# A change to a kernel

A Trainium2 kernel in raw Bass. Each change is traced through the code before it is run; then its result is given, and at the end why.

## The inputs

From the reference program:

~~~python
D_MODEL = 1024
BATCH = 1
SEQ = 256
DEPTH = 1
HEAD_DIM = 64
BRANCH_WIDTH = D_MODEL // 2
N_BRANCH = 3
CONV_WIDTH = BRANCH_WIDTH
CONV_K = 3
FOX_HEADS = BRANCH_WIDTH // HEAD_DIM
SWA_HEADS = BRANCH_WIDTH // HEAD_DIM
SWA_KV_HEADS = 2
SWA_GROUP = SWA_HEADS // SWA_KV_HEADS
WINDOW = 128
BLOCK = 128
N_BUCKETS = 32
MAX_DISTANCE = WINDOW
MEM_LEN = 256
X_HEADS = 4
X_HEAD_DIM = D_MODEL // X_HEADS
_FF_RAW = -(-8 * D_MODEL // 3)
D_FF = -(-_FF_RAW // 256) * 256
IN_COLS = (3 * CONV_WIDTH + 3 * FOX_HEADS * HEAD_DIM + FOX_HEADS
           + (SWA_HEADS + 2 * SWA_KV_HEADS) * HEAD_DIM + N_BRANCH * D_MODEL)
RMS_EPS = 1e-6
NEG_INF = -1e30
HG_HEADS = 8
HG_KEY_DIM = 128
HG_VAL_DIM = D_MODEL // HG_HEADS
HG_KEY = HG_HEADS * HG_KEY_DIM
HG_VAL = HG_HEADS * HG_VAL_DIM
HG_CHUNK = 64
SG_GROUPS = 8
SG_GROUP_DIM = 64
SG_WIDTH = SG_GROUPS * SG_GROUP_DIM
SG_CHUNK = 128
FFN_HIDDEN = ((8 * D_MODEL // 3 + 255) // 256) * 256
PLE_DIM = 256
EPS = 1e-6
def setup_inputs(seed=0):
    out = dict(first_inputs(seed))
    for name, value in second_inputs(seed + 1).items():
        if name != "x":
            out[name + "_2"] = value
    return out
def setup_inputs(seed=0):
    import zlib
    import numpy as np
    out = dict(_drawn_inputs(seed))
    spreads = {}
    factors = {'sink': 7.578,
     'xattn_norm_g': 4.187,
     'mem_norm_g': 2.726,
     'hg_norm_2': 2.713,
     'sg_ln_g_2': 2.677,
     'sg_ln_b_2': 5.68}
    for name, (base, spread) in spreads.items():
        noise = np.random.default_rng([zlib.crc32(name.encode()), seed]).standard_normal(out[name].shape)
        drawn = base * np.exp(spread * noise) if base else spread * noise
        out[name] = jnp.asarray(drawn.astype(out[name].dtype))
    for name, factor in factors.items():
        out[name] = (out[name] * factor).astype(out[name].dtype)
    return out
~~~

## The kernel

This version passes the check below. Parts that the changes do not touch are left out, as marked.

~~~python
import numpy as np
import concourse.bass as bass
from concourse import mybir
F32 = mybir.dt.float32
F32R = mybir.dt.float32r
U8 = mybir.dt.uint8
ALU = mybir.AluOpType
ACT = mybir.ActivationFunctionType
X_AXIS = mybir.AxisListType.X
P = 128
T = 256
EPS = 1e-6
# ... lines 13 to 28 left out
def constants():
    i = np.arange(P)
    ident = np.eye(P, dtype=np.float32)
# ... lines 32 to 54 left out
class Signal:
    def __init__(self, nc, name):
        self.sem, self.n, self.at = nc.alloc_semaphore(name), 0, {}
        self.counted = False
    def up(self, what):
        self.n += 1
        assert self.at.get(what, self.n) == self.n, what
        self.at[what] = self.n
        return self.sem, 1
    def on(self, what):
        return self.sem, self.at[what] if self.counted else 1
    def restart(self):
        self.n, self.counted = 0, True
class Count:
    def then_inc(self, *_):
        return self
# ... lines 71 to 75 left out
def build(nc, d, out):
    def at(name, shape, dt, kb):
        return nc.alloc_sbuf_tensor_at(name, shape, dt, offset=BASE + int(kb * KB))
# ... lines 79 to 86 left out
    HA = pair("ha", 8, 72)
    GC = at("gc", [P, P], F32, 88)
    ident = at("ident", [P, P], F32, 88.5)
# ... lines 90 to 95 left out
    zero = sc[:, 0:1]
    epsc = sc[:, 1:2]
    eps4 = sc[:, 2:3]
    X = at("xres", [P, 8, T], F32, 96)
# ... lines 100 to 121 left out
    bias = at("bias", [P, 8, 256], F32, 128)
# ... lines 123 to 168 left out
    ho = at("ho", [P, 4, T], F32, 140)
    hs = at("hs", [P, 4, T], F32, 144)
    hr = at("hr", [P, 4, T], F32, 148)
    ML = pair("ml", 8, 104)
    mtmp = [at(f"mtmp{i}", [P, 4, T], F32, 128 + 4 * i) for i in range(2)]
# ... lines 174 to 181 stand in the diff
    sinkc = sc[:, 8:16]
    fb = sc[0:16, 16:17]
    sel = sc[0:16, 40:64]
    lbc = sc[:, 100:116]
    lbm = sc[:, 116:132]
# ... lines 187 to 191 left out
    banks = [nc.alloc_psum_tensor(f"ps{i}", [P, 1024], F32) for i in range(4)]
    Sb = [banks[2][:, 0:512], banks[2][:, 512:1024]]
    Tb, Ob = banks[3][:, 0:512], banks[3][:, 512:1024]
    scratch = nc.dram_tensor("rel_rows", [8, 16, 384], F32)
    scr = scratch.ap()
# ... lines 197 to 202 stand in the diff
        return R[:, :].unsqueeze(1).broadcast_to([P, nm, T])
    def g_col(name, k):
        return GC[:, G_AT[name] + k:G_AT[name] + k + 1]
    s_id, s_m, s_x = sem("ld_ident"), [sem("ld_mem0"), sem("ld_mem1")], [sem("ld_x0"), sem("ld_x1")]
    s_g0, s_g, s_rb, s_m3, s_sink, s_fb, s_mk = (sem(f"ld_{n}") for n in (
        "gain0", "gain", "relb", "m3", "sink", "fbias", "masks"))
    s_small, s_scr, s_bias, s_x2 = (sem(f"ld_{n}") for n in ("small", "rows", "bias", "x_again"))
    s_ws, s_bsb, s_lng, s_lnb, s_p, s_out = (sem(f"ld_{n}") for n in ("ws", "bsb", "lng", "lnb", "p", "out"))
# ... lines 211 to 215 left out
    unit_done, half_done = signal("pe_unit"), signal("pe_half")
    pe_turn, pe_sum, pe_score, pe_val = (signal(f"pe_{n}") for n in ("turn", "sum", "score", "value"))
    hi_done, a_split, a_evac, a_stat, a_soft, a_mix = (signal(f"act_{n}") for n in (
        "hi", "split", "evac", "stat", "soft", "mix"))
    lo_done, v_split, v_evac, v_stat, v_soft, v_mix = (signal(f"dve_{n}") for n in (
        "lo", "split", "evac", "stat", "soft", "mix"))
    p_mix = signal("pool_mix")
    units, U, loaded, fills, ring = [], {}, [], [0] * RAW, []
# ... lines 224 to 236 left out
        for k0 in range(0, nk_total, step):
# ... lines 238 to 243 left out
        for k0 in range(0, nk_total, 4):
# ... lines 245 to 257 left out
    for k0 in (0, 4):
        parts = []
        for kk in range(4):
# ... lines 261 to 322 left out
    def whole(name):
        return unit_done.on(("unit", U[name][-1][0]))
    def half(name, j):
        return half_done.on((name, 0)) if j == 0 else whole(name)
# ... lines 327 to 331 left out
    def sync(e):
        def fetch(n):
# ... lines 334 to 338 left out
            for where, src in parts:
                e.dma_start(where(raw[n % RAW][:, 0:nk * ncol]), src).then_inc(s_raw[n % RAW], 16)
# ... lines 341 to 346 left out
        e.dma_start(ident[:, :], d["c_big"][:, 0:128]).then_inc(s_id, 16)
# ... lines 348 to 365 left out
        for i, (u, _, _) in enumerate(U["fq"]):
# ... lines 367 to 372 left out
        for g in range(8):
            e.dma_start(bias[16 * g:16 * g + 16, :, :],
# ... lines 375 to 408 left out
        for k in range(2):
            fetch_for_pair(e, fetch, "wa", k)
        e.wait_ge(*v_split.on(("ao", 1, 1)))
        e.dma_start(p_tm[:, :, :], d["p_2"].rearrange("a b (t p) n -> p (a b t) n", p=P)).then_inc(s_p, 16)
        fetch_for("wo0", "wo1", "ple0", "wo2", "wo3")
# ... lines 414 to 424 stand in the diff
            fetch(U[f"{name}{i}"][k][0] + 2 + RAW)
    def tensor(e):
        def weights(n):
            parts, nk, ncol = units[n]
            _, h, l = slots(n)
            view = "p (k n) -> p k n"
            return h.rearrange(view, k=nk), l.rearrange(view, k=nk)
        def arrived(n):
            e.wait_ge(*lo_done.on(n))
        def unit(name, i, H, s, ready=None, free=None, K=8, nm=4, width=P, off=0):
            n, k0, nk = U[name][i]
            wh, wl = weights(n)
            hi_x, lo_x = H[0], H[1]
            ps = banks[s]
            if free is not None:
                e.wait_ge(*free)
            arrived(n)
            tiles = [(m, kk) for kk in range(nk) for m in range(nm)]
# ... lines 443 to 445 left out
            for at_, (m, kk) in enumerate(tiles):
                k = k0 + kk
                if ready is not None and ready(k) != last_wait and m == 0:
                    last_wait = ready(k)
                    e.wait_ge(*last_wait)
                for j, (a, b) in enumerate(((wh, hi_x), (wh, lo_x), (wl, hi_x))):
                    mm = e.matmul(ps[0:width, m * T:(m + 1) * T], a[:, kk, m * width:(m + 1) * width], b[:, off + k, :],
                                  start=k == 0 and j == 0 and m % 2 == 0, stop=k == K - 1 and j == 2,
                                  skip_group_check=True)
                if at_ == len(tiles) - 1:
                    mm.then_inc(*unit_done.up(("unit", n)))
                elif k == K - 1 and m == 1:
                    mm.then_inc(*half_done.up((name, 0)))
        def piece(name, H, s, ready=None, free=None, K=8, last=False):
            last_wait = None
            for n, k0, nk in U[name]:
                wh, wl = weights(n)
                if free is not None and k0 == 0:
                    e.wait_ge(*free)
# ... lines 465 to 468 left out
                for m, kk in tiles:
                    k = k0 + kk
                    if ready is not None and ready(k) != last_wait and m == 0:
                        last_wait = ready(k)
                        e.wait_ge(*last_wait)
                    c, at_ = slice(m * P, (m + 1) * P), 512 * m
                    e.matmul(banks[s][:, at_:at_ + 512], wh[:, kk, c], H[2][:, :, k, :], start=k == 0, stop=False,
                             skip_group_check=True)
                    mm = e.matmul(banks[s][:, at_ + T:at_ + 512], wl[:, kk, c], H[0][:, k, :], start=False,
                                  stop=k == K - 1, skip_group_check=True)
                    if last and m == 0 and k == K - 1:
                        mm.then_inc(*half_done.up((name, 0)))
                mm.then_inc(*unit_done.up(("unit", n)))
        def linear(name, H, s, ready=None, free=None, between=None, K=8, **kw):
            for i in range(len(U[name])):
                unit(name, i, H, s, ready, free if i == 0 else None, K, **kw)
                if between is not None:
                    between(i)
        def both(names, H, ss, ready=None, frees=(None, None), between=None, K=8, **kw):
# ... lines 488 to 492 left out
        def unit_tm(name, i, H, s, free=None, ncol=512):
            n, k0, nk = U[name][i]
            wh, wl = weights(n)
            if free is not None:
                e.wait_ge(*free)
# ... lines 498 to 504 left out
            mm.then_inc(*unit_done.up(("unit", n)))
        def turn(name, src, s, g, free):
            if free is not None:
                e.wait_ge(*free)
            for k in range(4):
                for t_ in range(2):
                    mm = e.transpose(banks[s][:, k * T + t_ * P:k * T + t_ * P + P],
                                     src[:, t_, (4 * g + k) * P:(4 * g + k + 1) * P], ident[:, :])
                if k % 2:
                    mm.then_inc(*pe_turn.up((name, g, k // 2)))
        def rows_of(name, s, free):
            e.wait_ge(*free)
            for t_ in range(2):
                e.wait_ge(*v_stat.on(("diag", name, t_)))
                mm = e.matmul(banks[s][:, t_ * P:(t_ + 1) * P], ones[:, :], n_tm[:, 0, t_ * P:(t_ + 1) * P],
                              start=t_ == 0, stop=True, skip_group_check=True)
            mm.then_inc(*pe_sum.up(f"rows {name}"))
        def column_sums(name, buf, s, free, n, ready):
            e.wait_ge(*free)
            for k in range(n):
                if k % 2 == 0:
                    e.wait_ge(*ready(k // 2))
                mm = e.matmul(banks[s][:, 0:T], ones[:, :], buf[:, k, :], start=k == 0, stop=k == n - 1)
            mm.then_inc(*pe_sum.up(("sums", name)))
        def paired(names, H, ss, ready, frees):
            for i in range(2):
                e.wait_ge(*frees[i])
                arrived(U[names[i]][0][0])
            last_wait = None
            for k in range(8):
                if ready(k) != last_wait:
                    last_wait = ready(k)
                    e.wait_ge(*last_wait)
                for i in range(2):
                    n, _, _ = U[names[i]][0]
                    wh, wl = weights(n)
                    for m in range(2):
                        c, at_ = slice(m * P, (m + 1) * P), 512 * m
                        e.matmul(banks[ss[i]][:, at_:at_ + 512], wh[:, k, c], H[2][:, :, k, :], start=k == 0, stop=False,
                                 skip_group_check=True)
                        mm = e.matmul(banks[ss[i]][:, at_ + T:at_ + 512], wl[:, k, c], H[0][:, k, :], start=False,
                                      stop=k == 7, skip_group_check=True)
                    if k == 7:
                        mm.then_inc(*unit_done.up(("unit", n)))
        def sums_and_ple(name, s, free, i, ps, ready, ple_free):
            n, _, _ = U[f"ple{i}"][0]
# ... lines 551 to 561 stand in the diff
            e.wait_ge(*v_stat.on(("folded", name)))
            summed(0)
            summed(1)
            arrived(n)
            e.wait_ge(*ready)
            e.wait_ge(*ple_free)
            part(0)
            for k in (6, 7):
# ... lines 570 to 577 stand in the diff
                e.matmul(banks[3][:, 0:P], ones[:, :], ones[:, :], start=True, stop=True)
        e.wait_ge(*v_stat.on("constants"))
        keep_busy(8)
        e.wait_ge(s_g0, 32)
        e.wait_ge(s_id, 16)
        e.transpose(banks[3][:, 512:528], g_tm[0:16, :], ident[0:16, 0:16]).then_inc(*pe_turn.up("gains a"))
# ... lines 584 to 588 left out
        n, _, _ = U["fq"][0]
        wh, wl = weights(n)
        e.wait_ge(*a_split.on(("x", 0)))
        e.wait_ge(*hi_done.on(n))
        for j, (a, b) in enumerate(((wh, HA[0]), (wh, HA[1]), (wl, HA[0]))):
# ... lines 594 to 597 left out
            for k in range(2):
                for m in range(4):
                    mm = e.matmul(banks[0][:, m * T:(m + 1) * T], a[:, k, m * P:(m + 1) * P], b[:, k, :],
                                  start=k == 0 and j == 0 and m % 2 == 0, stop=False, skip_group_check=True)
        mm.then_inc(*unit_done.up(("unit", n)))
        e.wait_ge(s_x[1], 16)
        turn("x", x_tm, 2, 1, None)
        unit("fq", 1, HA, 0, x_ready)
# ... lines 606 to 608 left out
        unit("fq", 2, HA, 0, x_ready)
        rows_of("x", 3, v_stat.on("bt"))
        unit("fq", 3, HA, 0, x_ready)
        e.wait_ge(s_g, 16 * 11)
        e.wait_ge(*v_stat.on("gains a"))
        e.transpose(banks[3][:, 512:512 + G_N], g_tm[0:G_N, :], ident[0:G_N, 0:G_N]).then_inc(*pe_turn.up("gains b"))
        linear("fk", HA, 1, None, v_split.on(("x", 1)))
# ... lines 616 to 623 left out
        def scores(i):
# ... lines 625 to 633 left out
            if i == 0:
                e.wait_ge(*v_evac.on("fk"))
                e.wait_ge(*a_evac.on(("fv", 1)))
# ... lines 637 to 647 left out
            if w:
                mm = e.matmul(S[:, P:P + T], cA[b][:, P:T], cB[b][:, 0:T], start=False, stop=True,
                              skip_group_check=True)
            mm.then_inc(*pe_score.up(("attn", i)))
        def probs(i):
# ... lines 653 to 658 left out
            mm.then_inc(*pe_turn.up(("attn", i)))
        def values(i):
# ... lines 661 to 665 left out
            if i == 8:
                e.wait_ge(*a_evac.on(("sv", 1)))
            if i % 2 == 0 and i >= 2:
                e.wait_ge(*v_split.on(("y", i - 1)))
            e.matmul(Ob[row, 0:T], val[:, 0, c:c + 64], PT[i % 2][:, 0:T], start=True, stop=False,
                     skip_group_check=True)
            e.matmul(Ob[row, P:T], val[:, 1, c:c + 64], PT[i % 2][:, T:T + P], start=False, stop=True,
                     skip_group_check=True).then_inc(*pe_val.up(("attn", i)))
# ... lines 674 to 683 left out
        n, _, _ = U["skv"][0]
        wh, wl = weights(n)
        e.wait_ge(*v_evac.on("fg"))
        arrived(n)
        for k in range(8):
            for j, (a, b) in enumerate(((wh, HA[0]), (wh, HA[1]), (wl, HA[0]))):
                e.matmul(banks[0][:, 0:T], a[:, k, 0:P], b[:, k, :], start=k == 0 and j == 0, stop=k == 7 and j == 2,
                         skip_group_check=True)
        for t_ in range(2):
            for k in range(8):
                for j, (a, b) in enumerate(((wh, HA[0]), (wh, HA[1]), (wl, HA[0]))):
                    mm = e.matmul(banks[0][:, 512 + t_ * P:640 + t_ * P], b[:, k, t_ * P:(t_ + 1) * P],
                                  a[:, k, P:2 * P], start=k == 0 and j == 0, stop=k == 7 and j == 2,
                                  skip_group_check=True)
        mm.then_inc(*unit_done.up(("unit", n)))
        attention(1)
        linear("cc", HA, 1, None, v_evac.on("sq"), lambda i: attention(2 + i))
        e.wait_ge(*a_evac.on(("sv", 1)))
        linear("cu", HA, 0, None, v_evac.on("sk"), lambda i: attention(4 + i))
        linear("cb", HA, 1, None, v_evac.on("cc"), lambda i: attention(6 + i))
        for g in range(6):
            free = v_evac.on(("cu", "cb")[g]) if g < 2 else v_evac.on(f"gate{g - 2}")
# ... lines 706 to 787 left out
        def ffn(b, ss, ready, free_of, sums_bank, sums_free, name):
            for i in range(PIECES):
# ... lines 790 to 795 left out
                if b == "a" and i == 3:
# ... lines 797 to 800 left out
                    mm.then_inc(*pe_turn.up("ws"))
# ... lines 802 to 810 left out
        for i in range(4):
            free = (v_evac.on("ag9"), v_evac.on("au9"), v_stat.on(("ad", 0)), v_stat.on(("ad", 1)))[i]
# ... lines 813 to 833 left out
        def mix_values(i):
# ... lines 835 to 837 left out
            e.wait_ge(*a_evac.on((f"zi{i}", 1)))
            e.wait_ge(*(a_evac.on(("zv", 1)) if i == 0 else v_evac.on("bo")))
# ... lines 840 to 886 left out
        for m in range(4):
            for c in range(2):
                for u in range(2):
                    mm = e.matmul(banks[3][64 * u:64 * u + 64, m * T + c * P:m * T + c * P + P],
                                  zv[:, c, (2 * m + u) * 64:(2 * m + u) * 64 + 64], wsT[:, 2 * m + u, :], start=True,
                                  stop=True, skip_group_check=True)
        mm.then_inc(*pe_sum.up("spatial"))
        unit("fb1", 1, HA, 0)
        linear("zg1", HA, 1, None, a_mix.on(("sig", 1, 0)))
        linear("gb0", HA, 0, None, a_mix.on(("sig", 1, 1)), lambda i: mixer(1, 1 + i))
        linear("gb1", HA, 1, None, v_mix.on(("zg", 1)), lambda i: mixer(1, 3 + i))
        linear("wb0", BO, 0, lambda k: v_split.on("bo"), a_stat.on(("tanh", "gb0")), lambda i: mixer(1, 5), K=4)
        linear("wb1", BO, 1, None, a_stat.on(("tanh", "gb1")), lambda i: mixer(1, 6), K=4)
        linear("ga0", HA, 0, None, v_evac.on("wb0"), lambda i: mixer(1, 7 + i))
        linear("ga1", HA, 1, None, v_evac.on("wb1"), lambda i: mixer(1, 9 + i))
        def ao_ready(k):
            return v_split.on(("ao", k // 4, k % 4 // 2))
        unit("wa0", 0, AO, 0, ao_ready, a_stat.on(("tanh", "ga0")))
        mixer(1, 11)
        unit("wa1", 0, AO, 1, ao_ready, a_stat.on(("tanh", "ga1")))
        unit("wa0", 1, AO, 0, ao_ready)
        unit("wa1", 1, AO, 1, ao_ready)
# ... lines 909 to 912 left out
        for k in range(2):
            for t_ in range(2):
                mm = e.transpose(banks[0][:, k * T + t_ * P:k * T + t_ * P + P], p_tm[:, t_, k * P:(k + 1) * P],
                                 ident[:, :])
        mm.then_inc(*pe_turn.up("p"))
# ... lines 918 to 926 left out
        def x_ready_at(name):
            return lambda k: v_split.on((name, k if k < 2 else k // 2 + 1))
        ffn("b", (1, 3, 2, 0), x_ready_at("wo"), free_b, 0, a_evac.on(("pp", 0)), "ffn2")
        for i in range(4):
            free = (v_evac.on("bg9"), v_evac.on("bu9"), v_evac.on(("down", 0)), v_evac.on(("down", 1)))[i]
# ... lines 932 to 950 stand in the diff
        h = LEVEL[n]
        return a_mix.on(("am", i, n, w)) if h in (0, 64, 128) else v_mix.on(("am", i, n, w))
    def scalar(e):
        def hi(n):
            if n >= len(units):
                return
            r, h, _ = slots(n)
# ... lines 958 to 960 left out
            elif ring.index(n) >= SPLIT:
                e.wait_ge(*unit_done.on(("unit", ring[ring.index(n) - SPLIT])))
            e.activation(h, r, ACT.Copy).then_inc(*hi_done.up(n))
        def hi_for(*names):
            for name in names:
                for u, _, _ in U[name]:
                    hi(u + 2)
        def tables(name):
            e.preload_act_table_set(name)
        def scaled_hi(name, H_, g, src2, gain):
            for k in range(2):
                mm = e.activation(H_[0][:, 2 * g + k, :], src2(k), ACT.Copy, scale=gain(2 * g + k))
            mm.then_inc(*a_split.up((name, g)))
        def norm_hi(name, H_, gname, s, g, js=(0, 1)):
            for j in js:
                e.wait_ge(*pe_turn.on((name, g, j)))
                scaled_hi(name, H_, 2 * g + j, lambda k: banks[s][:, (2 * j + k) * T:(2 * j + k + 1) * T],
                          lambda c: g_col(gname, c))
        def rs_tm(name, src, col):
# ... lines 980 to 983 left out
            e.activation(sc[:, col:col + 2], sc[:, col:col + 2], ACT.Ln, bias=epsc,
                         scale=1.0 / 1024).then_inc(*a_stat.up(("ln", name)))
            e.wait_ge(*a_stat.on(("ln", name)))
            e.activation(sc[:, col:col + 2], sc[:, col:col + 2], ACT.Exp, bias=zero,
                         scale=-0.5).then_inc(*a_stat.up(("rs", name)))
        def evac_tm(name, s, dst, col=None):
            e.wait_ge(*whole(name))
            for t_ in range(2):
                e.activation(dst(t_), banks[s][:, t_ * 512:t_ * 512 + 512], ACT.Copy,
                             scale=1.0 if col is None else sc[:, col + t_:col + t_ + 1]).then_inc(*a_evac.up((name, t_)))
        def squares(name, src, buf, ready, scale_of=None):
            for g in range(4):
                e.wait_ge(*ready(g))
# ... lines 997 to 1002 left out
        def inverse_root(name, R, src, ready, scale=1.0 / 1024, bias=epsc):
            e.wait_ge(*ready)
            e.activation(R, src, ACT.Ln, bias=bias, scale=scale).then_inc(*a_stat.up(("ln", name)))
            e.wait_ge(*a_stat.on(("ln", name)))
            e.activation(R, R, ACT.Exp, bias=zero, scale=-0.5).then_inc(*a_stat.up(("r", name)))
# ... lines 1008 to 1027 left out
        e.wait_ge(*v_stat.on("lb zero"))
        e.activation(lbm, lbm, ACT.Exp, bias=zero).then_inc(*a_stat.up("lb"))
# ... lines 1030 to 1040 left out
        e.activation(cA[1][:, :], cA[1][:, :], ACT.Exp, bias=zero[0:16, :], scale=-1.0).then_inc(*a_stat.up("f exp"))
        e.wait_ge(*a_stat.on("f exp"))
        e.activation(cA[1][:, :], cA[1][:, :], ACT.Ln, bias=1.0).then_inc(*a_stat.up("f log"))
        def softmax(i):
# ... lines 1045 to 1047 left out
            if kind != "fox":
                e.activation(mx[:, 4:6], mx[:, 0:2], ACT.Exp, bias=sinkc[:, h:h + 1]).then_inc(*a_soft.up(("sink", i)))
# ... lines 1050 to 1052 left out
        def probs(i):
            e.wait_ge(*pe_turn.on(("attn", i)))
            if i >= 2:
                e.wait_ge(*pe_val.on(("attn", i - 2)))
            e.activation(PT[i % 2][:, :], Tb[:, 0:384], ACT.Copy).then_inc(*a_soft.up(("pt", i)))
        def y_hi(i):
# ... lines 1059 to 1063 left out
            e.activation(YH[:, y, :], Ob[:, 0:T], ACT.Copy).then_inc(*a_split.up(("y", i)))
# ... lines 1065 to 1072 left out
        e.wait_ge(*whole("skv"))
        for t_ in range(2):
            e.activation(sv[:, t_, :], banks[0][:, 512 + t_ * P:640 + t_ * P], ACT.Copy,
                         scale=sc[:, 22 + t_:23 + t_]).then_inc(*a_evac.up(("sv", t_)))
# ... lines 1077 to 1084 left out
        e.activation(YH[:, 0:4, :], cc[:, :, :], ACT.Copy).then_inc(*a_split.up("conv"))
        for i in range(6):
# ... lines 1087 to 1092 left out
            e.activation(gi, gi, ACT.Tanh, bias=zero, scale=0.5).then_inc(*a_stat.up(("gate", i)))
# ... lines 1094 to 1237 left out
        def mix_out(i):
            for j in range(2):
# ... lines 1240 to 1242 left out
                e.activation(hr[:, prs[j], :], hr[:, prs[j], :], ACT.Exp, bias=zero,
                             scale=-0.5).then_inc(*a_mix.up(("hr", i, j)))
# ... lines 1245 to 1248 left out
        def half_sigmoids(i, j):
            k_, g_ = ((kf, Pf), (kb, Pb))[j]
# ... lines 1251 to 1265 left out
        def half_logs(i, j):
            g_, l_, x_ = ((Pf, Qt[0], Xf), (Pb, Qt[1], Xb))[j]
# ... lines 1268 to 1306 left out
        for k, (u, _, _) in enumerate(U["zu"]):
            slot(u, 0, 2 + k)
        for t_ in range(2):
            e.activation(zv[:, t_, :], banks[3][:, t_ * 512:(t_ + 1) * 512], ACT.Gelu).then_inc(*a_evac.up(("zv", t_)))
        e.wait_ge(*whole("zu"))
        e.activation(zu[:, :, :], wide(banks[0][:, :]), ACT.Gelu).then_inc(*a_evac.up("zu"))
# ... lines 1313 to 1317 left out
        def tanh_zg(i):
            e.wait_ge(*whole(f"zg{i}"))
            if i:
                e.wait_ge(*v_mix.on(("q", 1)))
            e.activation(zt[:, :, :], wide(banks[1][:, :]), ACT.Tanh, bias=zero, scale=0.5).then_inc(
# ... lines 1323 to 1336 left out
        e.activation(var, var, ACT.Ln, bias=epsc).then_inc(*a_stat.up("zv ln"))
        e.wait_ge(*a_stat.on("zv ln"))
        e.activation(var, var, ACT.Exp, bias=zero, scale=-0.5).then_inc(*a_stat.up("zv r"))
# ... lines 1340 to 1353 left out
        e.activation(BO[0][:, :, :], bo[:, :, :], ACT.Copy).then_inc(*a_split.up("bo"))
        tanh_zg(1)
        def tanh_gate(name, gi, s):
            e.wait_ge(*whole(name))
            e.activation(gi, wide(banks[s][:, :]), ACT.Tanh, bias=zero, scale=0.5).then_inc(*a_stat.up(("tanh", name)))
# ... lines 1359 to 1365 left out
        for k, (u, _, _) in enumerate(U["ga0"]):
# ... lines 1367 to 1379 left out
        for i in range(2):
            for j in range(2):
                k0 = 4 * i + 2 * j
                e.wait_ge(*v_stat.on(("merged2", i, j)))
                e.activation(ML[0][:, k0:k0 + 2, :], mtmp[i][:, 2 * j:2 * j + 2, :], ACT.Copy,
                             scale=0.5).then_inc(*a_split.up(("ml", i, j)))
        def evac_pieces(name, square_name, piece, ss, before):
# ... lines 1387 to 1390 left out
            for g in range(3):
# ... lines 1392 to 1394 left out
                e.wait_ge(*whole(f"{piece}{g}"))
                e.activation(mix[:, 2 * g:2 * g + 2, :], split_sums(ss[g])[1], ACT.Copy).then_inc(*a_evac.up((name, g)))
            square(4)
            before(3)
            for m in range(2):
                e.wait_ge(*(half_done.on((f"{piece}3", 0)) if m == 0 else whole(f"{piece}3")))
                e.activation(mix[:, 6 + m, :], split_sums(ss[3])[1][:, m, :], ACT.Copy).then_inc(*a_evac.up((name, 3, m)))
            for m in range(2):
                square(6 + m, 1)
        def wo_before(g):
            if g == 0:
                hi_for("wo0", "wo1")
            elif g == 1:
                hi(U["ple0"][0][0] + 2)
                e.wait_ge(*pe_turn.on("p"))
                e.activation(PL[0][:, :, :], wide(banks[0][:, 0:512]), ACT.Copy).then_inc(*a_split.up("p"))
            else:
                hi_for(f"wo{g}")
        def bd_before(g):
            if g == 2:
                hi(U["ple1"][0][0] + 2)
            hi_for(f"bd{g}")
            if g == 0:
                tables("natural_log_exp_and_others")
        def add_normed(name, split_name, s, gain):
            inverse_root(name, Rm[:, :], banks[s][:, 0:T], pe_sum.on(("sums", name)))
            for g, (k, n) in enumerate(ROW_BLOCKS):
                e.wait_ge(*v_stat.on((split_name, g)))
                for k_ in range(k, k + n):
                    mm = e.activation(HA[0][:, k_, :], X[:, k_, :], ACT.Copy, scale=gain(k_))
# ... lines 1425 to 1431 stand in the diff
        ffn("b", "ffn2", lambda g: v_stat.on(("wo", g + 1)), 0, (1, 3, 2, 0))
        evac_pieces("down", "post ffn", "bd", (2, 0, 2, 0), bd_before)
# ... lines 1434 to 1455 stand in the diff
                hi(U[f"{name}{i}"][k][0] + 2)
    def vector(e):
        def lo(n):
            if n >= len(units):
                return
# ... lines 1461 to 1463 left out
        def lo_for(*names):
            for name in names:
                for u, _, _ in U[name]:
# ... lines 1467 to 1477 left out
        def split_lo(what, hi, lo_, src, scale=1.0):
            e.wait_ge(*a_split.on(what))
            if scale == 1.0:
                e.tensor_tensor(lo_, src, hi.bitcast(F32), ALU.subtract).then_inc(*v_split.up(what))
            else:
                e.scalar_tensor_tensor(out=lo_, in0=src, scalar=scale, in1=hi.bitcast(F32), op0=ALU.mult,
                                       op1=ALU.subtract).then_inc(*v_split.up(what))
        def diagonal(name, col):
            e.wait_ge(*a_stat.on(("rs", name)))
            for t_ in range(2):
                e.tensor_scalar(n_tm[:, 0, t_ * P:(t_ + 1) * P], ident[:, :], sc[:, col + t_:col + t_ + 1], None,
# ... lines 1489 to 1492 left out
        def evac(name, s, dst, R, scale=None, mark=True):
            e.wait_ge(*whole(name))
# ... lines 1495 to 1500 left out
        def fold(name, buf):
            e.wait_ge(*a_stat.on(("sq", name, 3)))
            e.tensor_tensor(buf[:, 0:4, :], buf[:, 0:4, :], buf[:, 4:8, :], ALU.add).then_inc(*v_stat.up(("fold4", name)))
            e.wait_ge(*v_stat.on(("fold4", name)))
            e.tensor_tensor(buf[:, 0:2, :], buf[:, 0:2, :], buf[:, 2:4, :], ALU.add).then_inc(*v_stat.up(("fold", name)))
# ... lines 1506 to 1509 left out
        e.wait_ge(*pe_turn.on("gains a"))
# ... lines 1511 to 1518 left out
        e.tensor_tensor(bt[:, :], banks[3][0:8, 0:384], small[0:8, 384:768], ALU.add).then_inc(*v_stat.up("bt"))
# ... lines 1520 to 1527 left out
        e.wait_ge(*pe_turn.on("gains b"))
# ... lines 1529 to 1531 left out
        e.tensor_tensor(lbm, gam, gam, ALU.subtract).then_inc(*v_stat.up("lb zero"))
# ... lines 1533 to 1542 left out
        e.tensor_scalar(omb, lbc, -1.0, 1.0, ALU.mult, ALU.add).then_inc(*v_stat.up("lb"))
# ... lines 1544 to 1549 left out
        e.wait_ge(*whole("fg"))
# ... lines 1551 to 1553 left out
        e.tensor_scalar(cA[0][:, :], cA[0][:, :], fb, None, ALU.add).then_inc(*v_stat.up("f logit"))
# ... lines 1555 to 1558 left out
        e.tensor_tensor_scan(cumc[:, :], cB[0][:, :], cA[1][:, :], 0.0, ALU.add, ALU.subtract).then_inc(
            *v_stat.up("cumulated"))
        def decays(i):
# ... lines 1562 to 1568 left out
            e.tensor_scalar(cB[b][:, :], cumc[:, :], sel[:, 1:2], sel[:, 16 + h:17 + h], ALU.mult,
                            ALU.add).then_inc(*v_soft.up(("c", i)))
        def softmax(i):
# ... lines 1572 to 1581 left out
            if i >= 3:
                e.wait_ge(*pe_turn.on(("attn", i - 3)))
# ... lines 1584 to 1594 left out
            if not w:
                e.tensor_tensor(mx[:, 2:4], mx[:, 2:4], mx[:, 4:6], ALU.add).then_inc(*v_soft.up(("sum", i)))
# ... lines 1597 to 1679 left out
        def add_half(name, linear, s, i, gain, bias_ready=None):
# ... lines 1681 to 1743 left out
        def ffn(b, name, ss):
            def prod_lo(i):
                split_lo((f"prod {b}", i), PR[0][:, 2 * i:2 * i + 2, :], PR[1][:, 2 * i:2 * i + 2, :], prod[i % 4][:, :, :])
            for i in range(PIECES):
                w = i % 4
                g_, p_ = silu[w][:, :, :], prod[w][:, :, :]
# ... lines 1750 to 1812 left out
        def half_gate(i, j):
            k_, g_, l_, x_ = ((kf, Pf, Qt[0], Xf), (kb, Pb, Qt[1], Xb))[j]
# ... lines 1815 to 1826 left out
        def half_log(i, j):
            g_, l_ = ((Pf, Qt[0]), (Pb, Qt[1]))[j]
# ... lines 1829 to 1841 left out
                e.tensor_tensor(Kt[0][:, :, :], kf[:, :, :], kb[:, :, :], ALU.add).then_inc(*v_mix.up(("k0", i)))
# ... lines 1843 to 1913 left out
        for t_ in range(2):
            e.wait_ge(*a_evac.on(("zv", t_)))
# ... lines 1916 to 1927 left out
        for t_ in range(2):
# ... lines 1929 to 1933 left out
            e.tensor_tensor(zv[:, t_, :], zv[:, t_, :], lnb[:, :], ALU.add).then_inc(*v_stat.up(("zv", t_)))
# ... lines 1935 to 1944 left out
        e.wait_ge(*a_evac.on("zu"))
# ... lines 1946 to 1958 left out
        for i in range(2):
            name, gi = f"wb{i}", gb[:, 4 * i:4 * i + 4, :]
            slot(U[name][0][0], 1, 5 + i)
            e.wait_ge(*whole(name))
# ... lines 1963 to 1965 left out
        for k, (u, _, _) in enumerate(U["ga0"]):
# ... lines 1967 to 1975 left out
        for i in range(2):
            e.wait_ge(*a_stat.on(("tanh", f"ga{i}")))
            e.wait_ge(*v_evac.on(f"wb{i}"))
            for j in range(2):
                r_, k0 = slice(2 * j, 2 * j + 2), 4 * i + 2 * j
                e.wait_ge(*half(f"wa{i}", j))
# ... lines 1982 to 1985 left out
                e.tensor_tensor(mtmp[i][:, r_, :], mtmp[i][:, r_, :], gb[:, k0:k0 + 2, :],
                                ALU.add).then_inc(*v_stat.up(("merged2", i, j)))
                split_lo(("ml", i, j), ML[0][:, k0:k0 + 2, :], ML[1][:, k0:k0 + 2, :], mtmp[i][:, r_, :], 0.5)
        def add_pieces(name, square_name, piece, ss, before):
            def fold_in(g):
# ... lines 1991 to 1993 left out
                e.tensor_tensor(nsq[:, 0:2, :], nsq[:, 0:2, :], nsq[:, 2 * g:2 * g + 2, :], ALU.add).then_inc(
                    *v_stat.up(("folded" if g == 2 else "fold", square_name)))
            for g in range(3):
# ... lines 1997 to 2000 left out
                e.wait_ge(*a_evac.on((name, g)))
                e.tensor_tensor(m_, split_sums(ss[g])[0], m_, ALU.add).then_inc(*v_evac.up((name, g)))
            fold_in(2)
            before(3)
            for m in range(2):
                m_ = mix[:, 6 + m, :]
                e.wait_ge(*a_evac.on((name, 3, m)))
                e.tensor_tensor(m_, split_sums(ss[3])[0][:, m, :], m_, ALU.add).then_inc(*v_evac.up((name, 3, m)))
# ... lines 2009 to 2024 left out
        def bd_before(g):
            if g == 2:
                lo(U["ple1"][0][0] + 2)
            lo_for(f"bd{g}")
        def add_normed(name, split_name, gname, gain):
# ... lines 2030 to 2039 left out
            for g, (k, n) in enumerate(ROW_BLOCKS):
                e.wait_ge(*v_stat.on(("nh", name, g)))
                x_ = X[:, k:k + n, :]
                e.tensor_tensor(x_, x_, nh[:, k:k + n, :], ALU.add).then_inc(*v_stat.up((split_name, g)))
# ... lines 2044 to 2047 left out
                for k_ in range(k, k + n):
                    mm = e.scalar_tensor_tensor(out=HA[1][:, k_, :], in0=X[:, k_, :], scalar=gain(k_),
                                                in1=HA[0][:, k_, :].bitcast(F32), op0=ALU.mult, op1=ALU.subtract)
                mm.then_inc(*v_split.up((split_name, g)))
        add_pieces("mix", "post mix", "wo", (2, 3, 1, 2), wo_before)
        add_normed("post mix", "wo", "norm_mix_post_2", lambda c: g_col("norm_ffn_pre_2", c))
        ffn("b", "ffn2", (1, 3, 2, 0))
        add_pieces("down", "post ffn", "bd", (2, 0, 2, 0), bd_before)
# ... lines 2056 to 2070 stand in the diff
                lo(U[f"{name}{i}"][k][0] + 2)
    def gpsimd(e):
        def mixer(i, n):
            h = LEVEL[n]
            Xfl, Xbu = halves(Xf[:, :, :], h)[0], halves(Xb[:, :, :], h)[1]
            Pfu, Pbl = halves(Pf[:, :, :], h)[1], halves(Pb[:, :, :], h)[0]
            shp = [P, 4 * T // (2 * h), h]
            if n == 1:
                e.wait_ge(*a_mix.on(("log k", i, 1)))
                e.wait_ge(*v_mix.on(("in ready", i)))
# ... lines 2081 to 2084 left out
            e.tensor_tensor(Xfl, Xfl, Pfu[:, :, h - 1:h].broadcast_to(shp), ALU.add).then_inc(*p_mix.up(("xf", i, n)))
            if n > 1:
                e.wait_ge(*a_mix.on(("kup", i, n)))
            e.tensor_tensor(Xbu, Xbu, Pbl[:, :, 0:1].broadcast_to(shp), ALU.add).then_inc(*p_mix.up(("xb", i, n)))
# ... lines 2089 to 2091 left out
    for engine in (sync, tensor, scalar, vector, gpsimd):
# ... lines 2093 to 2095 left out
    with nc.Block() as block:
        @block.sync
        def _(e):
            sync(e)
        @block.tensor
        def _(e):
            tensor(e)
        @block.scalar
        def _(e):
            scalar(e)
        @block.vector
        def _(e):
            vector(e)
        @block.gpsimd
        def _(e):
# ... lines 2111 to 2132 left out
~~~

## The check

Each version is built for the chip and then run in the instruction-level simulator with its race detector on. The run must end, and the outputs must be finite and agree with the reference within bounds. A version can fail by a data race, a semaphore race, a deadlock, NaN or inf, wrong values, a read of memory that it has not written, or a refusal by the build. The simulator fills memory that was never written with NaN and refuses most reads of bytes that still belong to an earlier tile.

## Change 1, to the kernel above

~~~diff
--- before.py
+++ after.py
@@ -174,8 +174,8 @@
     mix = at("mix", [P, 8, T], F32, 182)
     p_tm = at("p_tm", [P, 2, 256], F32, 120)
     PL = (at("pl_hi", [P, 2, T], F32R, 192), at("pl_lo", [P, 2, T], F32R, 194))
-    tg = [at(f"tg{i}", [P, 4, T], F32, 148 + 4 * i) for i in range(2)]
-    pp = at("pp", [P, 8, T], F32, 196)
+    tg = [at(f"tg{i}", [P, 2, 512], F32, 148 + 4 * i) for i in range(2)]
+    pp = at("pp", [P, 2, 1024], F32, 196)
     ple_hi, ple_lo = at("ple_hi", [P, 1024], F32R, 148), at("ple_lo", [P, 1024], F32R, 152)
     y_tm = at("y_tm", [P, 2, 1024], F32, 104)
     relb = sc[0:32, 32:40]
@@ -197,6 +197,9 @@
     def split_sums(s):
         two = banks[s][:, :].rearrange("p (m u t) -> p m u t", u=2, t=T)
         return two[:, :, 0, :], two[:, :, 1, :]
+    def by_rows(s):
+        return banks[s][:, :].rearrange("p (t n) -> p t n", t=2)
+    ENDS = [(0, 0, 512), (1, 0, 256), (1, 256, 512)]
     def wide(ap):
         return ap.rearrange("p (m t) -> p m t", t=T)
     def rows4(R, nm=4):
@@ -414,11 +417,11 @@
         ffn("b")
         fetch_for("pg0", "pg1")
         ov = out.rearrange("a (t p) n -> p (a t) n", p=P)
-        for i in range(2):
-            for j in range(2):
-                k0 = 4 * i + 2 * j
-                e.wait_ge(*a_evac.on(("y", i, j)))
-                e.dma_start(ov[:, :, k0 * P:k0 * P + T], y_tm[:, :, k0 * P:k0 * P + T]).then_inc(s_out, 16)
+        e.wait_ge(*v_stat.on(("out", 0)))
+        e.dma_start(ov[:, :, 0:512], y_tm[:, :, 0:512]).then_inc(s_out, 16)
+        for end, (t_, a, b) in enumerate(ENDS):
+            e.wait_ge(*v_stat.on(("out", 1, end)))
+            e.dma_start(ov[:, t_, 512 + a:512 + b], y_tm[:, t_, 512 + a:512 + b]).then_inc(s_out, 16)
         e.wait_ge(s_out, 64)
     def fetch_for_pair(e, fetch, name, k):
         for i in range(2):
@@ -551,11 +554,12 @@
             wh, wl = weights(n)
             def summed(k):
                 return e.matmul(banks[s][:, 0:T], ones[:, :], nsq[:, k, :], start=k == 0, stop=k == 7)
-            def part(m):
+            def part(q):
+                t_, c = q // 2, slice(T * (q % 2), T * (q % 2) + T)
                 for k in range(2):
                     for j, (a, b) in enumerate(((wh, PL[0]), (wh, PL[1]), (wl, PL[0]))):
-                        mm = e.matmul(banks[ps][:, m * T:(m + 1) * T], a[:, k, m * P:(m + 1) * P], b[:, k, :],
-                                      start=k == 0 and j == 0 and m % 2 == 0, stop=k == 1 and j == 2,
+                        mm = e.matmul(banks[ps][:, q * T:(q + 1) * T], b[:, k, t_ * P:(t_ + 1) * P], a[:, k, c],
+                                      start=k == 0 and j == 0 and q % 2 == 0, stop=k == 1 and j == 2,
                                       skip_group_check=True)
                 return mm
             e.wait_ge(*free)
@@ -570,8 +574,8 @@
                 e.wait_ge(*a_stat.on(("sq", name, k)))
                 mm = summed(k)
             mm.then_inc(*pe_sum.up(("sums", name)))
-            for m in (1, 2, 3):
-                mm = part(m)
+            for q in (1, 2, 3):
+                mm = part(q)
             mm.then_inc(*unit_done.up(("unit", n)))
         def keep_busy(n):
             for _ in range(n):
@@ -932,19 +936,42 @@
             piece(f"bd{i}", PR, (2, 0)[i % 2], (lambda k: v_split.on(("prod b", k // 2))) if i == 0 else None, free, K=22,
                   last=i == 3)
         sums_and_ple("post ffn", 1, v_evac.on("bg10"), 1, 3, v_split.on("p"), v_evac.on("bu10"))
-        linear("pg0", HA, 2, x_ready_at("bd"), v_evac.on(("down", 2)))
-        linear("pg1", HA, 0, None, v_evac.on(("down", 3, 1)))
+        def gate_unit(name, i, s, ready=None, free=None, ends=False):
+            n, k0, _ = U[name][i]
+            wh, wl = weights(n)
+            if free is not None:
+                e.wait_ge(*free)
+            arrived(n)
+            def product(t_, kk, a, b):
+                k = k0 + kk
+                for j, (w, x) in enumerate(((wh, HA[0]), (wl, HA[0]), (wh, HA[1]))):
+                    mm = e.matmul(banks[s][:, 512 * t_ + a:512 * t_ + b], x[:, k, t_ * P:(t_ + 1) * P], w[:, kk, a:b],
+                                  start=k == 0 and j == 0, stop=k == 7 and j == 2, skip_group_check=True)
+                return mm
+            if not ends:
+                for kk in range(4):
+                    if ready is not None:
+                        e.wait_ge(*ready(k0 + kk))
+                    for t_ in range(2):
+                        mm = product(t_, kk, 0, 512)
+            else:
+                for end, (t_, a, b) in enumerate(ENDS):
+                    for kk in range(4):
+                        mm = product(t_, kk, a, b)
+                    if end < 2:
+                        mm.then_inc(*half_done.up((name, end)))
+            mm.then_inc(*unit_done.up(("unit", n)))
+        gate_unit("pg0", 0, 2, x_ready_at("bd"), v_evac.on(("down", 2)))
+        gate_unit("pg0", 1, 2, x_ready_at("bd"))
         for i in range(2):
-            s = (1, 3)[i]
             e.wait_ge(*(a_stat.on(("ln", "post ffn")) if i == 0 else a_evac.on(("pp", 1))))
-            for j in range(2):
-                k0 = 4 * i + 2 * j
-                e.wait_ge(*v_stat.on(("out", i, j)))
-                for t_ in range(2):
-                    for k in range(2):
-                        mm = e.transpose(banks[s][:, 512 * j + t_ * T + k * P:512 * j + t_ * T + (k + 1) * P],
-                                         X[:, k0 + k, t_ * P:(t_ + 1) * P], ident[:, :])
-                mm.then_inc(*pe_turn.up(("out", i, j)))
+            for t_ in range(2):
+                for k in range(4):
+                    mm = e.transpose(banks[(1, 3)[i]][:, 512 * t_ + k * P:512 * t_ + (k + 1) * P],
+                                     X[:, 4 * i + k, t_ * P:(t_ + 1) * P], ident[:, :])
+            mm.then_inc(*pe_turn.up(("out", i)))
+        gate_unit("pg1", 0, 0, None, v_evac.on(("down", 3, 1)))
+        gate_unit("pg1", 1, 0, ends=True)
     def x_out(h):
         return Sb[h // 2] if h % 2 else Ob
     def mix_taken(i, n, w):
@@ -1425,7 +1452,7 @@
                 mm.then_inc(*a_split.up((split_name, g)))
         def ple(i, s):
             e.wait_ge(*whole(f"ple{i}"))
-            e.activation(pp[:, 4 * i:4 * i + 4, :], banks[s][:, :], ACT.Copy, scale=0.5).then_inc(*a_evac.up(("pp", i)))
+            e.activation(pp[:, :, 512 * i:512 * i + 512], by_rows(s), ACT.Copy, scale=0.5).then_inc(*a_evac.up(("pp", i)))
         evac_pieces("mix", "post mix", "wo", (2, 3, 1, 2), wo_before)
         add_normed("post mix", "wo", 3, lambda c: g_col("norm_ffn_pre_2", c))
         ple(0, 0)
@@ -1434,22 +1461,13 @@
         add_normed("post ffn", "bd", 1, lambda c: 1.0)
         ple(1, 3)
         hi_for("pg0")
-        def gate_out(i, s):
-            for j in range(2):
-                e.wait_ge(*half(f"pg{i}", j))
-                e.activation(tg[i][:, 2 * j:2 * j + 2, :], banks[s][:, 512 * j:512 * j + 512], ACT.Tanh, bias=zero,
-                             scale=0.5).then_inc(*a_stat.up(("tg", i, j)))
-        def turn_out(i, s):
-            for j in range(2):
-                k0 = 4 * i + 2 * j
-                e.wait_ge(*pe_turn.on(("out", i, j)))
-                e.activation(y_tm[:, :, k0 * P:k0 * P + T],
-                             banks[s][:, 512 * j:512 * j + 512].rearrange("p (t n) -> p t n", t=2),
-                             ACT.Copy).then_inc(*a_evac.up(("y", i, j)))
-        gate_out(0, 2)
-        turn_out(0, 1)
-        gate_out(1, 0)
-        turn_out(1, 3)
+        tables("exp_and_others")
+        e.wait_ge(*whole("pg0"))
+        e.activation(tg[0][:, :, :], by_rows(2), ACT.Tanh, bias=zero, scale=0.5).then_inc(*a_stat.up(("tg", 0)))
+        for end, (t_, a, b) in enumerate(ENDS):
+            e.wait_ge(*(half_done.on(("pg1", end)) if end < 2 else whole("pg1")))
+            e.activation(tg[1][:, t_, a:b], banks[0][:, 512 * t_ + a:512 * t_ + b], ACT.Tanh, bias=zero,
+                         scale=0.5).then_inc(*a_stat.up(("tg", 1, end)))
     def hi_for_pair(hi, name):
         for k in range(2):
             for i in range(2):
@@ -2056,15 +2074,21 @@
         add_normed("post ffn", "bd", "norm_ffn_post_2", lambda c: 1.0)
         lo_for("pg0")
         for i in range(2):
-            for j in range(2):
-                k0 = 4 * i + 2 * j
-                g_ = tg[i][:, 2 * j:2 * j + 2, :]
-                e.wait_ge(*a_stat.on(("tg", i, j)))
-                e.wait_ge(*a_evac.on(("pp", i)))
-                e.scalar_tensor_tensor(out=g_, in0=g_, scalar=1.0, in1=pp[:, k0:k0 + 2, :], op0=ALU.add,
-                                       op1=ALU.mult).then_inc(*v_stat.up(("gated", i, j)))
-                e.wait_ge(*v_stat.on(("gated", i, j)))
-                e.tensor_tensor(X[:, k0:k0 + 2, :], X[:, k0:k0 + 2, :], g_, ALU.add).then_inc(*v_stat.up(("out", i, j)))
+            c = slice(512 * i, 512 * i + 512)
+            e.wait_ge(*pe_turn.on(("out", i)))
+            e.wait_ge(*a_evac.on(("pp", i)))
+            e.tensor_tensor(y_tm[:, :, c], by_rows((1, 3)[i]), pp[:, :, c], ALU.add).then_inc(*v_stat.up(("turned", i)))
+        def gate_out(g_, y_, p_, what):
+            e.tensor_tensor(g_, g_, p_, ALU.mult).then_inc(*v_stat.up(("gated", what)))
+            e.wait_ge(*v_stat.on(("gated", what)))
+            e.tensor_tensor(y_, y_, g_, ALU.add).then_inc(*v_stat.up(what))
+        e.wait_ge(*a_stat.on(("tg", 0)))
+        gate_out(tg[0][:, :, :], y_tm[:, :, 0:512], pp[:, :, 0:512], ("out", 0))
+        for end, (t_, a, b) in enumerate(ENDS):
+            c = slice(512 + a, 512 + b)
+            e.wait_ge(*v_stat.on(("turned", 1)))
+            e.wait_ge(*a_stat.on(("tg", 1, end)))
+            gate_out(tg[1][:, t_, a:b], y_tm[:, t_, c], pp[:, t_, c], ("out", 1, end))
     def lo_for_pair(lo, name):
         for k in range(2):
             for i in range(2):
~~~

### Trace

1. The hunks in order.
- Buffers: `tg` becomes two [P, 2, 512] tiles at 148 and 152, `pp` one [P, 2, 1024] at 196. Byte sizes are unchanged.
- Helpers: `by_rows(s)` views a 1024-column PSUM tensor as [p, 2, 512]. `ENDS` is (0,0,512), (1,0,256), (1,256,512).
- sync: one output DMA of columns 0:512, then three for the ends, waiting on `v_stat`.
- `part(q)`: operands swapped, output by tokens.
- PE tail: `gate_unit` for pg0, eight transposes into banks[1] and eight into banks[3], then `gate_unit` for pg1 with ends.
- Scalar: `ple` writes `pp` by rows; `gate_out`/`turn_out` are replaced by a table preload and four Tanhs.
- Vector: `y_tm` = turned X + pp, then gating by part.

2. Output DMA count. One DMA plus three gives 4 × 16 = 64, and `e.wait_ge(s_out, 64)` matches. Each output column is written once: 0:512 for both t, then t=0 512:1024, t=1 512:768, t=1 768:1024.

3. `part(q)`. q=0: t_=0, c=0:256, output 0:256. q=1: output 256:512. q=2: t_=1, c=0:256, output 512:768. q=3: 768:1024. The stationary operand is `b[:, k, t_ * P:(t_ + 1) * P]`, 128 tokens; the moving one is 256 weight columns. So rows are tokens. Start is set at q=0 and q=2, once per 2 KiB bank; q=1 and q=3 find clear bits and overwrite. `by_rows` then gives [token, t, 512], which fits `pp[:, :, 512 * i:512 * i + 512]`.

4. Does `pp` touch new bytes early? `ple(0)` used to write 196 to 200 KiB; it now writes 196–198 and 200–202. What else may live at 200–202 at that moment stands in left-out lines, so this is not decided here.

5. Arithmetic. Scalar stores 0.5·ple. The gate is tanh(z/2). `y_tm` = X + pp, then + tg·pp, which is X + 0.5·ple·(1 + tanh(z/2)). That equals the old `(tg + 1) * pp + X`.

6. `gate_unit("pg0", 0, 2, ...)`: kk 0..3, t_ 0 and 1, three matmuls each, N=512, output 0:512 or 512:1024, one physical bank each. Start only at k=0, j=0 for each t_. Unit 1 has k=4..7 with no start. The three products are wh·HA0, wl·HA0, wh·HA1, the same set as before. `ready(k)` is waited on for every k in both units, so HA and X blocks up to ("bd", 4) are finished.

7. Transposes read X after those waits, and no later line writes X. i=0 waits on `("ln", "post ffn")`, the reader of the sums in banks[1]. i=1 waits on `("pp", 1)`, the reader of banks[3]. Output columns 512*t_ + k*P agree with `by_rows`.

8. Vector then waits on `pe_turn.on(("out", i))` and `a_evac.on(("pp", i))` before reading one PSUM input and one SBUF input, a legal pair. PE is by then writing banks[3] or banks[0], not the bank being read. `y_tm` at 104–112 overlies `ML[0]`, whose wo matmuls were issued before pg0; the Trainium skill's TensorE page says matmuls complete in program order, so the `pe_turn` count covers them.

9. `tg` overlies `ple_hi`/`ple_lo` at 148–156. Could Tanh overwrite weights still in use? `e.wait_ge(*whole("pg0"))` follows ple1 on the PE queue, so those reads have ended. Tanh belongs to the preloaded `exp_and_others` set.

10. Cycles. PE pg1 needs hi and lo of its units; both `hi_for("pg0")` and `lo_for("pg0")` are issued before scalar and vector wait for the pg0 results or the turns. The `("pp", 1)` Copy stands earlier on scalar. No cycle shows in the printed lines. `half_done` receives ("pg1", 0) and ("pg1", 1) once each, in PE order, and the third end uses `unit_done`.

11. Vector tail: ("gated", what) is waited on before the add, and ("turned", 1) before the ends. For ("out", 0) there is no explicit wait on ("turned", 0), but the wait on the later `v_stat` increment of "gated" covers it before `y_tm` is read.

12. Now the ends in PSUM. pg1 uses s=0. banks[0] is [P, 1024] F32, 4 KiB per partition, so two physical banks: columns 0:512 and 512:1024. End 0 covers 0:512, all of the first. End 1 is `512 * t_ + a` = 512 to 768, end 2 is 768 to 1024: both lie in the second.

13. PE finishes end 1 with `mm.then_inc(*half_done.up((name, end)))` and goes directly into end 2: 4 kk × 3 = 12 matmuls of N=256 into columns 768:1024. Scalar waits on `half_done.on(("pg1", 1))` and runs Tanh on `banks[0][:, 512:768]`. Does anything hold the end-2 matmuls until that Tanh has read, or hold the Tanh until end 2 is done? `product` has no wait; the unit's `free` and `arrived` waits come before the loop. The scalar wait names only end 1. Nothing orders the pair.

14. The bytes are disjoint, but the Trainium skill's PSUM page says two engines in the same bank and quadrant at once raise `PSUM_COLLISION`, measured also for disjoint columns. Both accesses span all 128 partitions. A different quadrant therefore does not separate them.

15. Is the overlap real in time? End 1's 12 matmuls take about 12 × 109 ns ≈ 1.3 µs warm, at the page's isolated gap. Tanh on end 0 takes 186 + 0.83 × 512 ≈ 0.6 µs, plus about 93 ns if its bias is a pointer. Scalar is therefore free when end 1 completes, and the next Tanh, about 0.4 to 0.5 µs, falls inside end 2's roughly 1.3 µs of writes.

16. The replaced form split work at 512 columns: `banks[s][:, 512 * j:512 * j + 512]`, and `unit` signals half after m=1. Each half was its own bank, so a reader of the first never met the writer of the second. The `ENDS` split at 256 is what puts reader and writer together. End 0's Tanh beside end 1's matmuls is harmless, being in different banks.

17. Weighing. Values, counts, start flags and waits otherwise close; the early `pp` bytes of step 4 remain unseen. The one firm fault is the Tanh on columns 512:768 against end-2 matmuls in the same 2 KiB bank, unordered and overlapping on the normal schedule. The forecast is a PSUM bank conflict reported as a data race; the remaining doubt is whether the checker judges by bank or by bytes.

Verdict before the run: it fails with a data race (chance of passing: 27 in 100).

### Result

The version failed with a data race.

~~~text
PsumBankConflict: PSUM bank conflict (core 0): Activation READ(ps0) and the earlier PE WRITE(ps0) both use PSUM bank 1, partitions 0-31, and nothing orders them: the earlier instruction is PE instruction #6997 and engine Activation is only synchronized with PE instructions through #6985.
Prior Instruction I-8201 :  PE Matmult out=[dt.float32@ps0_set+768:[[1024, 128], [1, 256]]] in=[dt.float32r@whi1_53_set+1792:[[2048, 128], [1, 256]], dt.float32r@ha_58_set+3968:[[4096, 128], [1, 128]]] start_tensor_calc=False stop_tensor_calc=True tile_size=(128, 128) tile_position=(0, 0)  update:S[pe_unit]++1
Current Instruction I-9645 : ACT Activation wait:S[pe_half]>=47 out=[dt.float32@tg1_169_set+512:[[1024, 128], [1, 256]]] in=[dt.float32@ps0_set+512:[[1024, 128], [1, 256]], dt.float32@sc_66_set:[[256, 128], [1, 1]], 0.5, 0] func=ActivationFunctionType.Tanh  update:S[act_stat]++1
~~~

## Trying a fix

Steps 12 and 13 found it: `pe_half` >= 47 covers PE through #6985, end 1's last matmul; #6997, twelve later, writes `ps0` from 768. Bank 1 needs one completion, so the end 1 Tanh must wait on `whole("pg1")`; another bank would also mean splitting unit 0's sums.

~~~diff
--- before.py
+++ after.py
@@ -959,5 +959,5 @@
                     for kk in range(4):
                         mm = product(t_, kk, a, b)
-                    if end < 2:
+                    if end == 0:
                         mm.then_inc(*half_done.up((name, end)))
             mm.then_inc(*unit_done.up(("unit", n)))
@@ -1466,5 +1466,5 @@
         e.activation(tg[0][:, :, :], by_rows(2), ACT.Tanh, bias=zero, scale=0.5).then_inc(*a_stat.up(("tg", 0)))
         for end, (t_, a, b) in enumerate(ENDS):
-            e.wait_ge(*(half_done.on(("pg1", end)) if end < 2 else whole("pg1")))
+            e.wait_ge(*(half_done.on(("pg1", 0)) if end == 0 else whole("pg1")))
             e.activation(tg[1][:, t_, a:b], banks[0][:, 512 * t_ + a:512 * t_ + b], ACT.Tanh, bias=zero,
                          scale=0.5).then_inc(*a_stat.up(("tg", 1, end)))
~~~

Both Tanhs on bank 1 now follow the last pg1 matmul, while end 0 still overlaps work in the other bank. The row layout and three output ends remain. The unused second half increment goes at its only producer, so no printed wait lacks its count. PE waits on nothing later from scalar, so no cycle arises. A fault in the last gate or output DMA could still have been hidden. Chance of passing: 91 in 100.

The patched version passed the check.

The pass confirms that ordering the end 1 Tanh after the last pg1 matmul removes the conflict; it was not run on a chip. This cures the fault and keeps the row layout and three output ends. It gives up the end 1 Tanh running beside the end 2 matmuls. "must wait on `whole("pg1")`" is too strong: holding end 2 on PE until `a_stat` counts `("tg", 1, 1)` would also order the pair. Dropping the second half increment was not tested alone.

## Why change 1 failed

The Trainium skill's PSUM page gives the rule: order accesses of two engines by bank and quadrant, whatever columns they touch. Before the change the half signal fell on the bank boundary.

A chip would be harmed too if the accesses overlap: the PSUM page measured PSUM_COLLISION at disjoint columns of one bank and quadrant, with colliding reads mostly wrong. This kernel on a chip: not run.

The trace in hindsight. The forecast was right. Steps 12 to 14 decided it and hold: the shared bank, the scalar wait that "names only end 1", and the bank rule. Step 15's timings recount correctly (12 × 109 ns is about 1.3 µs), but the ordering gap alone is enough for the checker. The doubt in step 17, bank or bytes, is settled: bank. Step 4 rested on left-out lines about what lives at 200 to 202 KiB; the patched version keeps the same `pp` and passes, so that doubt is closed for the simulator only.

To carry over. When an evacuation is split so that an engine reads one part of a PSUM result while PE still writes the next, check that the part read and the part being written lie in different 2 KiB banks (512 fp32 columns each) or in different 32-partition quadrants, or that the read is ordered with the later matmuls; disjoint columns are not enough.
